# A change to a kernel

A Trainium2 kernel in Tile for eight cores. Each change is traced through the code before it is run; then its result is given, and at the end why.

## The inputs

From the reference program:

~~~python
D_MODEL = 1024
BATCH = 1
SEQ = 1024
DEPTH = 1
CHUNK = 64
Q_BLOCK = 128
MEM_LEN = 256
POOL_WIDTH = D_MODEL
POOL_WINDOWS = (2, 4, 8, 16)
POOL_GROUPS = len(POOL_WINDOWS)
POOL_GROUP_DIM = POOL_WIDTH // POOL_GROUPS
DIFF_HEADS = 8
DIFF_HEAD_DIM = 64
DIFF_WIDTH = DIFF_HEADS * 2 * DIFF_HEAD_DIM
LAMBDA_INIT_BASE = 0.8
LAMBDA_INIT_AMP = 0.6
LAMBDA_INIT_RATE = 0.3
REL_BUCKETS = 32
REL_MAX_DIST = 128
CROSS_HEADS = 4
CROSS_HEAD_DIM = D_MODEL // CROSS_HEADS
D_FF = 4 * D_MODEL
IN_WIDTH = POOL_WIDTH + 3 * DIFF_WIDTH
EPS = 1e-6
NEG_INF = -1e30
kernel_name = "hybrid_pool_diffattn_gated_encoder"
_drawn_inputs = setup_float32
def setup_float32(seed: int = 0) -> dict:
    key = jax.random.key(0)
    ks = jax.random.split(key, 32)
    f32 = jnp.float32
    def nrm(k, shape, fan_in):
        return jax.random.normal(k, shape, f32) * (fan_in ** -0.5)
    def gain(k, shape):
        return 1.0 + 0.05 * jax.random.normal(k, shape, f32)
    L = DEPTH
    return {
        "x": jax.random.normal(ks[0], (BATCH, SEQ, D_MODEL), f32),
        "mem": jax.random.normal(ks[1], (BATCH, MEM_LEN, D_MODEL), f32),
        "norm_mix_g": gain(ks[2], (L, D_MODEL)),
        "w_in": nrm(ks[3], (L, D_MODEL, IN_WIDTH), D_MODEL),
        "w_pool_group": nrm(ks[4], (L, POOL_GROUPS, POOL_GROUP_DIM, POOL_GROUP_DIM), POOL_GROUP_DIM),
        "pool_scale": gain(ks[5], (L, POOL_WIDTH)),
        "w_a_proj": nrm(ks[6], (L, POOL_WIDTH, D_MODEL), POOL_WIDTH),
        "lambda_q1": 0.1 * jax.random.normal(ks[7], (L, DIFF_HEAD_DIM), f32),
        "lambda_k1": 0.1 * jax.random.normal(ks[8], (L, DIFF_HEAD_DIM), f32),
        "lambda_q2": 0.1 * jax.random.normal(ks[9], (L, DIFF_HEAD_DIM), f32),
        "lambda_k2": 0.1 * jax.random.normal(ks[10], (L, DIFF_HEAD_DIM), f32),
        "subln_g": gain(ks[11], (L, 2 * DIFF_HEAD_DIM)),
        "rel_bias": 0.1 * jax.random.normal(ks[12], (REL_BUCKETS, DIFF_HEADS), f32),
        "w_b_proj": nrm(ks[13], (L, DIFF_WIDTH, D_MODEL), DIFF_WIDTH),
        "w_gate": nrm(ks[14], (L, D_MODEL, 2 * D_MODEL), D_MODEL),
        "b_gate": 0.01 * jax.random.normal(ks[15], (L, 2 * D_MODEL), f32),
        "w_out": nrm(ks[16], (L, D_MODEL, D_MODEL), D_MODEL),
        "norm_cross_g": gain(ks[17], (L, D_MODEL)),
        "norm_mem_g": gain(ks[18], (L, D_MODEL)),
        "w_cq": nrm(ks[19], (L, D_MODEL, D_MODEL), D_MODEL),
        "w_ckv": nrm(ks[20], (L, D_MODEL, 2 * D_MODEL), D_MODEL),
        "w_co": nrm(ks[21], (L, D_MODEL, D_MODEL), D_MODEL),
        "norm_mlp_g": gain(ks[22], (L, D_MODEL)),
        "w_ff1": nrm(ks[23], (L, D_MODEL, D_FF), D_MODEL),
        "w_ff2": nrm(ks[24], (L, D_FF, D_MODEL), D_FF),
        "final_norm_g": gain(ks[25], (D_MODEL,)),
    }
def setup_float32(seed=0):
    import zlib
    import numpy as np
    out = dict(_drawn_inputs(seed))
    spreads = {}
    factors = {'lambda_k1': 200.0,
     'lambda_q2': 8.0,
     'lambda_k2': 8.0,
     'subln_g': 2.698,
     'b_gate': 8.0,
     'norm_cross_g': 8.0,
     'norm_mem_g': 8.0,
     'lambda_q1': 64.0,
     'norm_mlp_g': 6.488}
    for name, (base, spread) in spreads.items():
        noise = np.random.default_rng([zlib.crc32(name.encode()), seed]).standard_normal(out[name].shape)
        drawn = base * np.exp(spread * noise) if base else spread * noise
        out[name] = __import__('jax').numpy.asarray(drawn.astype(out[name].dtype))
    for name, factor in factors.items():
        out[name] = (out[name] * factor).astype(out[name].dtype)
    return out
def setup_inputs():
    return {k: jnp.asarray(v).astype(jnp.bfloat16) for k, v in setup_float32(0).items()}
~~~

## The kernel

This version passes the check below. Parts that the changes do not touch are left out, as marked.

~~~python
import numpy as np
import concourse.bass as bass
from concourse import mybir
from concourse.replica_groups import get_cc_xor_peer_info
AX = ("core_a", "core_b", "hbm")
BF = mybir.dt.bfloat16
F16 = mybir.dt.float16
F32 = mybir.dt.float32
AF = mybir.ActivationFunctionType
ALU = mybir.AluOpType
XAX = mybir.AxisListType.X
EPS = 1e-6
def input_shard_spec():
    return {
        "x": (None, AX, None),
        "rel_bias": (None, AX),
        "mem": (None, "hbm", None),
        "w_cq": (None, None, ("core_a", "core_b")),
        "w_co": (None, ("core_a", "core_b"), None),
        "w_ff1": (None, None, "hbm"),
        "w_ff2": (None, "hbm", None),
    }
def _bucket(rel):
    edges = [(1, 1), (2, 2), (3, 3), (4, 4), (5, 5), (6, 6), (7, 7), (8, 8), (12, 9), (16, 10),
             (23, 11), (32, 12), (46, 13), (64, 14), (91, 15)]
    n, b = abs(rel), 0
    for lo, v in edges:
        if n >= lo:
            b = v
    return b + (16 if rel > 0 else 0)
def _onehot():
    oh = np.zeros((32, 512), np.float16)
    for j in range(383):
        oh[_bucket(j - 255), j] += 1.0
        oh[15, j] -= 1.0
    return oh
# ... lines 37 to 51 left out
def kernel(tc, ins, outs):
    nc = tc.nc
    out = outs[0]
    V, S, T, P, SP = nc.vector, nc.scalar, nc.tensor, nc.gpsimd, nc.sync
# ... lines 56 to 62 left out
    def bcast(ap2d, n, parts=128):
        return bass.AP(ap2d.tensor, ap2d.offset, [[0, parts], [1, n]])
    def act(o, i, f=AF.Copy, **k):
        return S.activation(o, i, f, **k)
    def powr(o, ms, eps):
        act(o, ms, AF.Ln, bias=eps)
        act(o, o, AF.Exp, scale=-0.5)
    from contextlib import ExitStack
    es = ExitStack()
    with es:
        es.enter_context(tc.manual_schedule(engines={mybir.EngineType.SP}))
        W = es.enter_context(tc.sbuf_pool(name="W", bufs=6))
        K = es.enter_context(tc.sbuf_pool(name="K", bufs=1))
        dram = es.enter_context(tc.tile_pool(name="dram", bufs=1, space=bass.MemoryType.DRAM))
        S.preload_act_table_set("natural_log_exp_and_others")
        ident = K.tile([128, 128], F16, name="ident")
        identb = K.tile([128, 128], BF, name="identb")
        onesb = K.tile([128, 128], BF, name="onesb")
        V.memset(onesb[:], 1.0)
        epsc = K.tile([128, 1], F32, name="epsc")
        V.memset(epsc[:], EPS)
        rows = K.tile([64, 128], BF, name="rows")
        gT = K.tile([128, 64], F32, name="gT")
        xoT = K.tile([128, 8, 128], BF, name="xoT")
        poolA = K.tile([128, 8, 128], F16, name="poolA")
        gateA = K.tile([128, 16, 128], F16, name="gateA")
        oA = K.tile([128, 8, 128], F16, name="oA")
        gfB = K.tile([128, 1024], BF, name="gfB")
        pg = K.tile([128, 8, 256], BF, name="pg")
        tT = K.tile([128, 8, 128], F16, name="tT")
        ya = K.tile([128, 8, 128], F16, name="ya")
        xT = W.tile([128, 2, 8, 4, 128], F16, name="xT", tag="W")
        wa = W.tile([128, 8, 1024], BF, name="wa", tag="W")
        wb = W.tile([128, 8, 1024], BF, name="wb", tag="W")
        wo = W.tile([128, 8, 1024], BF, name="wo", tag="W")
        Ga = W.tile([128, 8, 8, 128], F16, name="Ga", tag="W")
        Va = W.tile([128, 8, 1024], F16, name="Va", tag="W")
        pss = ExitStack()
        psS = pss.enter_context(tc.psum_pool(name="psS", bufs=1))
        def mmt(shape=(128, 512), dt=F32):
            return psS.tile(list(shape), dt, name="mm", tag="mm", bufs=2)
        def dense_T(w, rhs, h):
            pt = mmt((128, 4, 128))
            for j in range(4):
                c0 = (h * 4 + j) * 128
                for d in range(8):
                    T.matmul(pt[:, j, :], lhsT=w[:, d, c0:c0 + 128], rhs=rhs[:, d, :], start=(d == 0), stop=(d == 7))
            return pt
        def load_ff1(j):
            SP.dma_start(f1[j][:], ins["w_ff1"][0, :, j * 1024:(j + 1) * 1024].rearrange("(t p) c -> p t c", p=128))
        with tc.sbuf_pool(name="A", bufs=1) as A:
            wst = A.tile([128, 4, 8, 128], BF, name="wst")
            wg = A.tile([128, 2, 8, 128], BF, name="wg")
            wc = A.tile([128, 8, 768], BF, name="wc")
            wco = A.tile([128, 2, 1024], BF, name="wco")
            wcqT = A.tile([128, 2, 1024], BF, name="wcqT")
            xo = A.tile([128, 1024], BF, name="xo")
            mem = A.tile([128, 1024], BF, name="mem")
            xoN = A.tile([128, 8, 128], F16, name="xoN", tag="t1")
            mnT = A.tile([128, 8, 128], F16, name="mnT", tag="t2")
            ckT = A.tile([128, 2, 128], F16, name="ckT")
            cvT = A.tile([128, 2, 128], F16, name="cvT")
            Gr = A.tile([128, 8, 128], F16, name="Gr")
            Vr = A.tile([128, 1024], F16, name="Vr")
            pm = A.tile([128, 384], F16, name="pm")
            Bm = A.tile([128, 256], BF, name="Bm")
            qT = A.tile([128, 1024], F16, name="qT")
            kT = A.tile([128, 1024], F16, name="kT")
            vu = A.tile([128, 8, 256], F16, name="vu")
            gateT = A.tile([128, 2, 8, 128], F16, name="gateT")
            oS = A.tile([128, 8, 128], F32, name="oS")
            oSS = A.tile([128, 8], F32, name="oSS")
# ... lines 135 to 137 left out
            def wslice(c):
                return w_in[0, :, bass.ds(pid * 128 + ((1, 2, 3, 0)[c] * 1024), 128)].rearrange("(t p) c -> p t c", p=128)
            def row_load(eng, i, nm):
                eng.dma_start(rows[i * 8:(i + 1) * 8, :], ins[nm][0, :].rearrange("(t p) -> t p", p=128))
            relb = A.tile([32, 1], BF, name="relb")
            ohs = A.tile([32, 512], F16, name="ohs")
# ... lines 144 to 158 left out
            lv = A.tile([128, 4, 64], BF, name="lv")
            for i, nm in enumerate(("lambda_q1", "lambda_k1", "lambda_q2", "lambda_k2")):
                SP.dma_start(lv[:, i, :], bcast(ins[nm][0:1, :], 64))
            fp = psS.tile([128, 512], F32, name="fp", tag="po")
            rbB = A.tile([32, 128], BF, name="rbB")
            V.tensor_copy(rbB[:], relb[:, 0:1].to_broadcast([32, 128]))
            T.matmul(fp[:], lhsT=rbB[:], rhs=ohs[:], start=True, stop=True)
            Fs = A.tile([128, 512], BF, name="Fs", tag="on")
            V.tensor_copy(Fs[:], fp[:])
            fd = dram.tile([128, 512], BF, name="fd")
            S.dma_start(fd[:], Fs[:])
            fda = fd[:]
            def tok_norm(src, dstT, gcol, jk, name, on_act, sent=None):
                ss = A.tile([128, 4], F32, name=name + "s")
                if sent is not None:
                    V.scalar_tensor_tensor(jk[:, 0:512], src[:, 0:512], 1.0 / 1024, src[:, 0:512], ALU.mult, ALU.mult, accum_out=ss[:, 2:3])
                    act(jk[:, 512:1024], src[:, 512:1024], AF.Square, scale=1.0 / 32, accum_out=ss[:, 3:4])
                    V.tensor_tensor(ss[:, 0:1], ss[:, 2:3], ss[:, 3:4], ALU.add)
                elif on_act:
                    act(jk, src[:], AF.Square, scale=1.0 / 32, accum_out=ss[:, 0:1])
                else:
                    V.scalar_tensor_tensor(jk, src[:], 1.0 / 1024, src[:], ALU.mult, ALU.mult, accum_out=ss[:, 0:1])
                powr(ss[:, 1:2], ss[:, 0:1], epsc[:, 0:1])
                xn = A.tile([128, 1024], F16, name="xn", tag="xn", bufs=2)
                V.tensor_scalar(xn[:], src[:], ss[:, 1:2], None, ALU.mult)
                for h in range(2):
                    pt = mmt((128, 4, 128), F16)
                    for d in range(4):
                        T.transpose(pt[:, d, :], xn[:, (h * 4 + d) * 128:(h * 4 + d + 1) * 128], ident[:])
                    if h and sent is not None:
                        for d in range(4):
                            act(dstT[:, h * 4 + d, :], pt[:, d, :], scale=gT[:, gcol + h * 4 + d:gcol + h * 4 + d + 1])
                    else:
                        V.tensor_tensor(dstT[:, h * 4:(h + 1) * 4, :], pt[:], gT[:, gcol + h * 4:gcol + h * 4 + 4].unsqueeze(2).to_broadcast([128, 4, 128]), ALU.mult)
                    if sent is not None:
                        sent(h)
            V.tensor_copy(identb[:], ident[:])
            rp = psS.tile([128, 8], BF, name="rp", tag="po")
# ... lines 197 to 199 left out
            def x_send(h):
                xinc.append(cc.remote_dma_broadcast_einops(xT[:, h].rearrange("p r t f -> p r (t f)"),
                                                           xoN[:, h * 4:(h + 1) * 4, :].rearrange("p t f -> p (t f)"),
                                                           remote_sem=cc.sems[5 + h], repeat="R p f -> S p R f"))
            tok_norm(xo, xoN, 0, wcqT[:, 0, :], "x", False, x_send)
            with tc.issue_after(cc.last_trigger.ins):
                P.memset(mem[0:1, 0:1], 0.0)
            SP.dma_start(mem[:], ins["mem"][0])
            hh = pid // 2
            SP.dma_start(wc[:, :, 0:256], ins["w_ckv"][0, :, bass.ds(hh * 256, 256)].rearrange("(t p) c -> p t c", p=128))
# ... lines 210 to 216 left out
            for j in range(2):
                SP.dma_start(wg[:, j], ins["w_gate"][0, :, bass.ds(pid * 128 + j * 1024, 128)].rearrange("(t p) c -> p t c", p=128))
            SP.dma_start(pg[:], ins["w_pool_group"][0].rearrange("g (t p) c -> p (g t) c", p=128))
            for w_, nm in ((wa, "w_a_proj"), (wb, "w_b_proj"), (wo, "w_out")):
                SP.dma_start(w_[:], ins[nm][0].rearrange("(t p) c -> p t c", p=128))
            SP.dma_start(gfB[:], bcast(ins["final_norm_g"][:], 1024))
            for h in range(2):
                cc.wait_inc(cc.sems[5 + h], xinc[h], acquire=[xT[:, h]])
            rp2 = psS.tile([128, 64], BF, name="rp2", tag="po")
            T.transpose(rp2[:, 0:43], rows[0:43, :], identb[0:43, 0:43])
            V.tensor_copy(gT[:, 8:43], rp2[:, 8:43])
            V.tensor_scalar(gT[:, 16:24], gT[:, 16:24], 1.0 / 16.0, None, ALU.mult)
            V.tensor_scalar(gT[:, 42:43], gT[:, 42:43], 0.8, None, ALU.mult)
            P.dma_start(pm[:], pm_c[bass.ds(pid * 128, 128), :])
            wu = mmt()
            for _ in range(8):
                T.matmul(wu[:], lhsT=ident[:], rhs=wst[:, 0, 0:4, :], start=True, stop=True)
            ls = A.tile([128, 8], F32, name="ls")
            lj = A.tile([128, 64], F32, name="lj")
            for i in range(2):
                V.tensor_tensor(lj[:], lv[:, 2 * i, :], lv[:, 2 * i + 1, :], ALU.mult)
                V.tensor_reduce(ls[:, i:i + 1], lj[:], XAX, ALU.add)
            act(ls[:, 2:4], ls[:, 0:2], AF.Exp)
            V.tensor_tensor(ls[:, 4:5], ls[:, 3:4], ls[:, 2:3], ALU.subtract)
            V.tensor_scalar(ls[:, 4:5], ls[:, 4:5], -0.2, None, ALU.add)
            nlam = ls[:, 4:5]
            qk = [psS.tile([128, 1024], F32, name="sp", tag="sp", bufs=2) for _ in range(2)]
            for dh in range(2):
                for hf, c in ((1, 1), (0, 1), (1, 0), (0, 0)):
                    for d in range(dh * 4, dh * 4 + 4):
                        T.matmul(qk[c][:, hf * 512:(hf + 1) * 512].rearrange("p (a b) -> p a b", a=4), lhsT=wst[:, c, d, :],
                                 rhs=xT[:, dh, hf * 4:(hf + 1) * 4, d % 4, :], start=(d == 0), stop=(d == 7))
            V.tensor_copy(kT[:, 512:1024], qk[1][:, 512:1024])
            act(kT[:, 0:512], qk[1][:, 0:512])
            act(qT[:, 512:1024], qk[0][:, 512:1024], scale=0.125)
            V.tensor_scalar(qT[:, 0:512], qk[0][:, 0:512], 0.125, None, ALU.mult)
            incs = {}
            def arrive(i, t):
                cc.wait_inc(cc.sems[i], incs[i], acquire=[t])
            def a2a(i, dst, src):
                incs[i] = cc.remote_dma_broadcast_einops(dst, src, remote_sem=cc.sems[i], rearrange="R p S f -> S p R f")
            def gather(i, dst, src):
                incs[i] = cc.remote_dma_broadcast_einops(dst, src, remote_sem=cc.sems[i], repeat="R p f -> S p R f")
            poolT = A.tile([128, 8, 128], F16, name="poolT", tag="xn", bufs=2)
            oT = A.tile([128, 8, 128], F16, name="oT", tag="t1")
            def gcol(c0):
                return gT[:, c0:c0 + 4].unsqueeze(2).to_broadcast([128, 4, 128])
            def vu_work(t):
                p = []
                def mm():
                    pv = mmt((128, 2, 256))
                    p.append(pv)
                    for j in range(2):
                        for d in range(8):
                            T.matmul(pv[:, j, :].rearrange("p (a c) -> p a c", a=2), lhsT=xT[:, d // 4, t + j, d % 4, :], rhs=wst[:, 2:4, d, :],
                                     start=(d == 0), stop=(d == 7))
                def ev():
                    (act if t % 4 == 0 else V.tensor_copy)(vu[:, t:t + 2, :], p[0][:])
                return mm, ev
            def pool_work(h):
                p = []
                def mm():
                    pp = mmt((128, 4, 128))
                    p.append(pp)
                    for j in range(4):
                        i = h * 4 + j
                        T.matmul(pp[:, j, :], lhsT=vu[:, i, 128:256], rhs=pm[:, 128:256] if i == 0 else pm[:, 0:128], start=True, stop=(i == 0))
                        if i:
                            T.matmul(pp[:, j, :], lhsT=vu[:, i - 1, 128:256], rhs=pm[:, 256:384], start=False, stop=True)
                def ev():
                    act(poolT[:, h * 4:(h + 1) * 4, :], p[0][:])
                return mm, ev
            def gate_work(j, hf):
                p = []
                def mm():
                    pgt = mmt()
                    p.append(pgt)
                    for d in range(8):
                        T.matmul(pgt[:].rearrange("p (a b) -> p a b", a=4), lhsT=wg[:, j, d, :], rhs=xT[:, d // 4, hf * 4:(hf + 1) * 4, d % 4, :], start=(d == 0), stop=(d == 7))
                def ev():
                    th = A.tile([128, 512], F32, name="th", bufs=2)
                    V.tensor_scalar(th[:], p[0][:], gT[:, 40 + j:41 + j], -80.0, ALU.add, ALU.max)
                    act(th[:], th[:], AF.Exp, scale=-1.0)
                    act(th[:], th[:], AF.Ln, bias=1.0)
                    act(gateT[:, j, hf * 4:(hf + 1) * 4, :], th[:].rearrange("p (a b) -> p a b", a=4), AF.Exp, scale=-1.0)
                return mm, ev
            def ckv_work(half):
                p = []
                def mm():
                    pc = mmt((128, 4, 128))
                    p.append(pc)
                    for e in range(2):
                        for d in range(8):
                            T.matmul(pc[:, e, :], lhsT=wc[:, d, half * 256 + e * 128:half * 256 + (e + 1) * 128], rhs=mnT[:, d, :], start=(d == 0), stop=(d == 7))
                def ev():
                    act((ckT, cvT)[half][:], p[0][:, 0:2, :])
                return mm, ev
            def wcq_work(e):
                p = []
                def mm():
                    pt = mmt((128, 1024), BF)
                    p.append(pt)
                    for d in range(8):
                        T.transpose(pt[:, d * 128:(d + 1) * 128], wc[:, d, 512 + e * 128:512 + (e + 1) * 128], identb[:])
                def ev():
                    act(wcqT[:, e, :], p[0][:])
                return mm, ev
            def G_work(h):
                p = []
                def mm():
                    pgm = mmt((128, 4, 128))
                    p.append(pgm)
                    for d in range(4):
                        for e in range(2):
                            dd = h * 4 + d
                            T.matmul(pgm[:, d, :], lhsT=wcqT[:, e, dd * 128:(dd + 1) * 128], rhs=ckT[:, e, :], start=(e == 0), stop=(e == 1))
                def ev():
                    V.tensor_tensor(Gr[:, h * 4:(h + 1) * 4, :], p[0][:], gcol(16 + h * 4), ALU.mult)
                return mm, ev
            def V_work(n):
                p = []
                def mm():
                    pvm = mmt()
                    p.append(pvm)
                    for e in range(2):
                        T.matmul(pvm[:], lhsT=cvT[:, e, :], rhs=wco[:, e, n * 512:(n + 1) * 512], start=(e == 0), stop=(e == 1))
                def ev():
                    act(Vr[:, n * 512:(n + 1) * 512], p[0][:])
                return mm, ev
            def xo_work(h):
                p = []
                def mm():
                    pt = mmt((128, 4, 128), BF)
                    p.append(pt)
                    for d in range(4):
                        T.transpose(pt[:, d, :], xo[:, (h * 4 + d) * 128:(h * 4 + d + 1) * 128], identb[:])
                def ev():
                    act(xoT[:, h * 4:(h + 1) * 4, :], p[0][:])
                return mm, ev
            def group_work(h):
                p = []
                def mm():
                    pt = mmt((128, 4, 128))
                    p.append(pt)
                    for j in range(4):
                        ct = h * 4 + j
                        g, dc = ct // 2, ct % 2
                        for c in range(2):
                            T.matmul(pt[:, j, :], lhsT=pg[:, 2 * g + c, dc * 128:(dc + 1) * 128], rhs=poolA[:, 2 * g + c, :], start=(c == 0), stop=(c == 1))
                def ev():
                    V.tensor_tensor(tT[:, h * 4:(h + 1) * 4, :], p[0][:], gcol(8 + h * 4), ALU.mult)
                return mm, ev
            def ya_work(h):
                p = []
                def mm():
                    p.append(dense_T(wa, tT, h))
                def ev():
                    V.tensor_tensor(ya[:, h * 4:(h + 1) * 4, :], p[0][:], gateA[:, h * 4:(h + 1) * 4, :], ALU.mult)
                return mm, ev
            sS = A.tile([128, 8, 2], F32, name="sS")
            st = {}
            def Sc(i):
                L = 128 * (i + 1)
                both = psS.tile([128, 1024], F32, name="sp", tag="sp", bufs=2) if i < 4 else None
                st[i] = [both, []]
                for m in range(2):
                    sp = both[:, m * 512:(m + 1) * 512] if i < 4 else psS.tile([128, 1024], F32, name="sp", tag="sp", bufs=2)
                    lo = m * 64
                    b0 = max(0, L - 256)
                    for c0 in range(0, L, 512):
                        c1 = min(L, c0 + 512)
                        T.matmul(sp[:, c0:c1], lhsT=qT[lo:lo + 64, i * 128:(i + 1) * 128], rhs=kT[lo:lo + 64, c0:c1], start=True, stop=(c1 <= b0))
                    for blk in range(b0, L, 128):
                        o0 = 256 - (L - blk)
                        last = blk + 128 == L or (blk + 128) % 512 == 0
                        T.matmul(sp[:, blk:blk + 128], lhsT=identb[:], rhs=Bm[:, o0:o0 + 128], start=False, stop=last)
                    st[i][1].append(sp)
            def Mx(i):
                L = 128 * (i + 1)
                mx = A.tile([128, 2], F32, name="mx", bufs=2)
                both, sp = st[i]
                if i < 4:
                    V.tensor_reduce(mx[:], both[:].rearrange("p (m k) -> p m k", m=2)[:, :, 0:L], XAX, ALU.max, negate=True)
                else:
                    for m in range(2):
                        V.tensor_reduce(mx[:, m:m + 1], sp[m][:, 0:L], XAX, ALU.max, negate=True)
                st[i].append(mx)
            def Ex(i):
                L = 128 * (i + 1)
                pp = []
                for m in range(2):
                    p = A.tile([128, 1024], F16, name=f"p{m}", bufs=2)
                    act(p[:, 0:L], st[i][1][m][:, 0:L], AF.Exp, bias=st[i][2][:, m:m + 1], accum_out=sS[:, i, m:m + 1])
                    pp.append(p)
                st[i] = pp
            def St(i):
                L = 128 * (i + 1)
                r = A.tile([128, 2], F32, name="r", bufs=2)
                V.reciprocal(r[:, 0:1], sS[:, i, 1:2])
                V.scalar_tensor_tensor(r[:, 1:2], sS[:, i, 0:1], nlam, r[:, 0:1], ALU.mult, ALU.mult)
                aa = A.tile([128, 1024], BF, name="aa", bufs=2)
                V.scalar_tensor_tensor(aa[:, 0:L], st[i][1][:, 0:L], r[:, 1:2], st[i][0][:, 0:L], ALU.mult, ALU.add)
                st[i] = aa
            def Tr(i):
                at = psS.tile([128, 1024], BF, name="at", tag="at")
                for j in range(i + 1):
                    T.transpose(at[:, j * 128:(j + 1) * 128], st[i][:, j * 128:(j + 1) * 128], identb[:])
                st[i] = at
            def Ae(i, on_act):
                aT = A.tile([128, 1024], BF, name="aT", bufs=2)
                (act if on_act else V.tensor_copy)(aT[:, 0:128 * (i + 1)], st[i][:, 0:128 * (i + 1)])
                st[i] = aT
            def PV(i):
                po = psS.tile([128, 512], F32, name="po", tag="po")
                for j in range(i + 1):
                    T.matmul(po[:, 0:128], lhsT=st[i][:, j * 128:(j + 1) * 128], rhs=vu[:, j, 0:128], start=(j == 0), stop=(j == i))
                st[i] = po
            def Oe(i):
                act(oS[:, i, :], st[i][:, 0:128], AF.Square, scale=128.0 ** -0.5, accum_out=oSS[:, i:i + 1])
                V.tensor_copy(oS[:, i, :], st[i][:, 0:128])
            def finish(lo):
                ep = A.tile([128, 4], F32, name="ep", bufs=2)
                V.scalar_tensor_tensor(ep[:], sS[:, lo:lo + 4, 0], EPS, sS[:, lo:lo + 4, 0], ALU.mult, ALU.mult)
                V.tensor_tensor(oSS[:, lo:lo + 4], oSS[:, lo:lo + 4], ep[:], ALU.add)
                act(oSS[:, lo:lo + 4], oSS[:, lo:lo + 4], AF.Ln)
                act(oSS[:, lo:lo + 4], oSS[:, lo:lo + 4], AF.Exp, scale=-0.5)
                on = A.tile([128, 4, 128], F16, name="on", tag="on")
                V.tensor_tensor(on[:], oS[:, lo:lo + 4, :], oSS[:, lo:lo + 4].unsqueeze(2).to_broadcast([128, 4, 128]), ALU.mult)
                pt = mmt((128, 4, 128), F16)
                for j in range(4):
                    T.transpose(pt[:, j, :], on[:, j, :], ident[:])
                act(oT[:, lo:lo + 4, :], pt[:], scale=gT[:, 42:43])
            vw = [vu_work(t) for t in (0, 2, 4, 6)]
            pw = [pool_work(h) for h in range(2)]
            gw = [[gate_work(j, h) for h in range(2)] for j in range(2)]
            cw = [ckv_work(h) for h in range(2)]
            qw = [wcq_work(h) for h in range(2)]
            Gw = [G_work(h) for h in range(2)]
            Vw = [V_work(h) for h in range(2)]
            xw = [xo_work(h) for h in range(2)]
            rw = [group_work(h) for h in range(2)]
            yw = [ya_work(h) for h in range(2)]
            def both(w):
                w[0]()
                w[1]()
            with tc.manual_schedule(engines={mybir.EngineType.PE, mybir.EngineType.DVE, mybir.EngineType.Activation}):
                Sc(7)
                Mx(7)
                vw[0][0]()
                Ex(7)
                vw[1][0]()
                vw[0][1]()
                vw[1][1]()
                Sc(6)
                St(7)
                vw[2][0]()
                Tr(7)
                Mx(6)
                vw[3][0]()
                vw[2][1]()
                Ae(7, True)
                vw[3][1]()
                Ex(6)
                PV(7)
                Sc(5)
                St(6)
                Oe(7)
                both(pw[0])
                Tr(6)
                both(pw[1])
                Ae(6, True)
                a2a(0, poolA[:], poolT[:])
                Mx(5)
                gw[0][0][0]()
                PV(6)
                Ex(5)
                gw[0][0][1]()
                Oe(6)
                Sc(4)
                St(5)
                gw[0][1][0]()
                Tr(5)
                Mx(4)
                Ae(5, True)
                gw[0][1][1]()
                Ex(4)
                PV(5)
                Oe(5)
                a2a(1, gateA[:, 0:8, :], gateT[:, 0])
                tok_norm(mem, mnT, 24, wcqT[:, 1, :], "m", True)
                Sc(3)
                St(4)
                cw[0][0]()
                Tr(4)
                Mx(3)
                Ae(4, False)
                cw[0][1]()
                cw[1][0]()
                Ex(3)
                cw[1][1]()
                PV(4)
                Oe(4)
                Sc(2)
                St(3)
                both(qw[0])
                Mx(2)
                Tr(3)
                both(qw[1])
                Ae(3, False)
                Ex(2)
                Gw[0][0]()
                PV(3)
                Gw[0][1]()
                Oe(3)
                Sc(1)
                St(2)
                Gw[1][0]()
                Tr(2)
                Mx(1)
                Gw[1][1]()
                gather(2, Ga[:].rearrange("p r t f -> p r (t f)"), Gr[:].rearrange("p t f -> p (t f)"))
                Ae(2, True)
                Ex(1)
                both(Vw[0])
                PV(2)
                both(Vw[1])
                gather(3, Va[:], Vr[:])
                Oe(2)
                Sc(0)
                St(1)
                gw[1][0][0]()
                Mx(0)
                Tr(1)
                Ae(1, False)
                Ex(0)
                gw[1][0][1]()
                PV(1)
                Oe(1)
                St(0)
                finish(4)
                arrive(0, poolA[:])
                gw[1][1][0]()
                Tr(0)
                Ae(0, False)
                gw[1][1][1]()
                a2a(7, gateA[:, 8:16, :], gateT[:, 1])
                PV(0)
                Oe(0)
                both(rw[0])
                both(rw[1])
                both(xw[0])
                finish(0)
                both(xw[1])
                arrive(1, gateA[:, 0:8, :])
                yw[0][0]()
                yw[0][1]()
            ya_fill = lambda h: both(yw[h])
            arrive(2, Ga[:])
            arrive(3, Va[:])
            inc = cc.remote_dma_broadcast_einops(oA[:], oT[:], remote_sem=cc.sems[4], rearrange="R p S f -> S p R f")
            ya_fill(1)
            f1 = [W.tile([128, 8, 1024], BF, name="f1_0", tag="W")]
            f1.append(W.tile([128, 8, 1024], BF, name="f1_1", tag="W"))
            with tc.issue_after(cc.last_trigger.ins):
                P.memset(f1[0][0:1, 0, 0:1], 0.0)
            load_ff1(0)
            load_ff1(1)
            arrive(7, gateA[:, 8:16, :])
            cc.wait_inc(cc.sems[4], inc, acquire=[oA[:]])
            ccs.close()
        pss.close()
        psS = es.enter_context(tc.psum_pool(name="ps2", bufs=4, reuse_waits="tile"))
        def mmt(shape=(128, 512), dt=F32):
            return psS.tile(list(shape), dt, name="mm", tag="mm")
        def acc(shape=(128, 512)):
            return psS.tile(list(shape), F32, name="acc", tag="acc")
        with tc.sbuf_pool(name="B", bufs=1, reuse_waits="tile") as B:
            hx = B.tile([128, 513], F32, name="hx")
            hnm = B.tile([128, 513], F32, name="hnm")
# ... lines 596 to 599 left out
            frec = B.tile([128, 1024], F16, name="frec")
            uall = B.tile([128, 8, 2, 512], F16, name="uall")
            rsall = B.tile([128, 8, 1], F32, name="rsall")
            P.memset(uall[:], 0.0)
            P.memset(rsall[:], 0.0)
            cc2 = es.enter_context(tc.collective(replica_groups=groups, sems=5, shared_outs=[hnm[:], frec[:], uall[:], rsall[:]]))
            PE_ = [mybir.EngineType.Pool]
            def to_mate(dst, src, sem):
                for arm in tc.SwitchCoreId(PE_, n=128):
                    p = get_cc_xor_peer_info(arm.logical, 1)
                    cc2.remote_dma(dst, src, remote_sem=sem, pid=p.peer_pid, routing_id=p.peer_routing_id, dma_engine_mask=p.peer_dma_mask)
                    n = bin(p.peer_dma_mask).count("1")
                cc2.wait_inc(sem, n, acquire=[dst])
            def to_first(dst, src, sem):
                for arm in tc.SwitchCoreId(PE_, n=128):
                    r = arm.logical % 8
                    if r:
                        p = get_cc_xor_peer_info(arm.logical, r)
                        cc2.remote_dma(dst(r), src, remote_sem=sem, pid=p.peer_pid, routing_id=p.peer_routing_id, dma_engine_mask=p.peer_dma_mask)
                    else:
                        P.tensor_copy(dst(0), src)
            def first_arrives(tiles_sems):
                nopt = B.tile([1, 1], F32, name="nopt", bufs=2)
                for arm in tc.SwitchCoreId(PE_, n=128):
                    if arm.logical % 8:
                        P.memset(nopt[:], 0.0)
                    else:
                        tot = sum(bin(get_cc_xor_peer_info(arm.logical + q, q).peer_dma_mask).count("1") for q in range(1, 8))
                        for t, sem in tiles_sems:
                            cc2.wait_inc(sem, tot, acquire=[t])
            f2 = []
            def load_ff2(j):
                t = W.tile([128, 8, 1024], BF, name=f"f2_{j}", tag="W")
                SP.dma_start(t[:], ins["w_ff2"][0, j * 1024:(j + 1) * 1024, :].rearrange("(t p) c -> p t c", p=128))
                f2.append(t)
            def dense_O(w, rhs, h):
                pt = mmt((128, 4, 128))
                for dh in range(2):
                    for j in range(4):
                        c0 = (h * 4 + j) * 128
                        for d in range(dh * 4, dh * 4 + 4):
                            T.matmul(pt[:, j, :], lhsT=w[:, d, c0:c0 + 128], rhs=rhs[:, d, :], start=(j == 0 and d == 0), stop=(j == 3 and d == 7))
                return pt
            mT = B.tile([128, 8, 128], F16, name="mT")
            mt = B.tile([128, 8, 128], F16, name="mt")
# ... lines 645 to 651 left out
            h1 = B.tile([128, 8, 128], F16, name="h1")
            sq = B.tile([128, 8, 128], BF, name="sq")
# ... lines 654 to 659 left out
            def mean_sq(sq, out, p):
                ps = mmt()
                for d in range(8):
                    T.matmul(ps[:, 0:1], lhsT=sq[:, d, :], rhs=onesb[:, 0:1], start=(d == 0), stop=(d == 7))
                act(out, ps[:, 0:1], AF.Ln, scale=1.0 / 1024, bias=epsc[:, 0:1])
                act(out, out, AF.Exp, scale=p)
            rs1 = B.tile([128, 1], F32, name="rs1")
            cmx = B.tile([128, 4], F32, name="cmx")
            csm = B.tile([128, 4], F32, name="csm")
            cp = B.tile([128, 1024], F16, name="cp")
            pT = B.tile([128, 8, 128], F16, name="pT")
# ... lines 671 to 694 left out
            h2 = B.tile([128, 8, 128], F16, name="h2")
            sq2 = B.tile([128, 8, 128], BF, name="sq2", tag="sq")
# ... lines 697 to 702 left out
            fT = B.tile([128, 2, 16, 128], BF, name="fT")
            fo = [[acc() for _ in range(2)] for _ in range(2)]
            def ff1(who, rhs, b):
                pt = dense_O(f1[b // 2], rhs, b % 2)
                rl = B.tile([128, 4, 128], BF, name="rl", bufs=2)
                act(rl[:], pt[:], AF.Relu)
                V.tensor_tensor(fT[:, who, b * 4:(b + 1) * 4, :], rl[:], rl[:], ALU.mult)
            def ff2(who, n, k0, k1):
                for k in range(k0, k1):
                    T.matmul(fo[who][n][:], lhsT=fT[:, who, k, :], rhs=f2[k // 8][:, k % 8, n * 512:(n + 1) * 512],
                             start=(k == 0), stop=(k == 15))
# ... lines 714 to 718 left out
            h2t = B.tile([128, 1024], F16, name="h2t")
# ... lines 720 to 727 left out
            fpart = B.tile([128, 1024], F16, name="fpart")
# ... lines 729 to 732 left out
            h2f = B.tile([128, 1024], F16, name="h2f")
            V.tensor_tensor(h2f[:], h2t[:], frec[:], ALU.add)
            fs = B.tile([128, 4], F32, name="fs")
            fj = B.tile([128, 512], BF, name="fj")
            hf = B.tile([128, 2, 512], F16, name="hf")
            u = [B.tile([128, 512], F16, name=f"u{n}") for n in range(2)]
# ... lines 739 to 751 left out
            oall = B.tile([128, 8, 2, 512], BF, name="oall")
# ... lines 753 to 760 left out
~~~

## The check

Each version is built for the chip and then run in the instruction-level simulator with its race detector on. The run must end, and the outputs must be finite and agree with the reference within bounds. A version can fail by a data race, a semaphore race, a deadlock, NaN or inf, wrong values, a read of memory that it has not written, or a refusal by the build. The simulator fills memory that was never written with NaN and refuses most reads of bytes that still belong to an earlier tile. Tile gives a tile its slot at its first write; tiles of one tag take their slots in the order in which the code first writes them, while other ready work may be reordered; a deadlock over slots is found when the kernel is built.

## Change 1, to the kernel above

~~~diff
--- before.py
+++ after.py
@@ -240,6 +240,12 @@
             V.tensor_tensor(ls[:, 4:5], ls[:, 3:4], ls[:, 2:3], ALU.subtract)
             V.tensor_scalar(ls[:, 4:5], ls[:, 4:5], -0.2, None, ALU.add)
             nlam = ls[:, 4:5]
+            off = ls[:, 6:8]
+            V.scalar_tensor_tensor(ls[:, 5:6], nlam, -1.0, nlam, ALU.mult, ALU.max)
+            V.tensor_scalar(ls[:, 5:6], ls[:, 5:6], 1.0, 64.0, ALU.max, ALU.mult)
+            act(ls[:, 6:7], ls[:, 5:6], AF.Ln)
+            V.tensor_scalar(ls[:, 6:7], ls[:, 6:7], -1.0, None, ALU.mult)
+            V.memset(ls[:, 7:8], -4.1588830833596715)
             qk = [psS.tile([128, 1024], F32, name="sp", tag="sp", bufs=2) for _ in range(2)]
             for dh in range(2):
                 for hf, c in ((1, 1), (0, 1), (1, 0), (0, 0)):
@@ -271,7 +277,7 @@
                             T.matmul(pv[:, j, :].rearrange("p (a c) -> p a c", a=2), lhsT=xT[:, d // 4, t + j, d % 4, :], rhs=wst[:, 2:4, d, :],
                                      start=(d == 0), stop=(d == 7))
                 def ev():
-                    (act if t % 4 == 0 else V.tensor_copy)(vu[:, t:t + 2, :], p[0][:])
+                    (act if t % 6 == 0 else V.tensor_copy)(vu[:, t:t + 2, :], p[0][:])
                 return mm, ev
             def pool_work(h):
                 p = []
@@ -284,22 +290,25 @@
                         if i:
                             T.matmul(pp[:, j, :], lhsT=vu[:, i - 1, 128:256], rhs=pm[:, 256:384], start=False, stop=True)
                 def ev():
-                    act(poolT[:, h * 4:(h + 1) * 4, :], p[0][:])
+                    V.tensor_copy(poolT[:, h * 4:(h + 1) * 4, :], p[0][:])
                 return mm, ev
-            def gate_work(j, hf):
-                p = []
-                def mm():
-                    pgt = mmt()
-                    p.append(pgt)
+            def gate_work(j):
+                th = A.tile([128, 1024], F32, name="th")
+                p = [None, None]
+                def mm(hf):
+                    p[hf] = mmt()
                     for d in range(8):
-                        T.matmul(pgt[:].rearrange("p (a b) -> p a b", a=4), lhsT=wg[:, j, d, :], rhs=xT[:, d // 4, hf * 4:(hf + 1) * 4, d % 4, :], start=(d == 0), stop=(d == 7))
-                def ev():
-                    th = A.tile([128, 512], F32, name="th", bufs=2)
-                    V.tensor_scalar(th[:], p[0][:], gT[:, 40 + j:41 + j], -80.0, ALU.add, ALU.max)
-                    act(th[:], th[:], AF.Exp, scale=-1.0)
-                    act(th[:], th[:], AF.Ln, bias=1.0)
-                    act(gateT[:, j, hf * 4:(hf + 1) * 4, :], th[:].rearrange("p (a b) -> p a b", a=4), AF.Exp, scale=-1.0)
-                return mm, ev
+                        T.matmul(p[hf][:].rearrange("p (a b) -> p a b", a=4), lhsT=wg[:, j, d, :], rhs=xT[:, d // 4, hf * 4:(hf + 1) * 4, d % 4, :], start=(d == 0), stop=(d == 7))
+                def clamp(hf):
+                    V.tensor_scalar(th[:, hf * 512:(hf + 1) * 512], p[hf][:], gT[:, 40 + j:41 + j], -80.0, ALU.add, ALU.max)
+                def sig(k):
+                    if k == 0:
+                        act(th[:], th[:], AF.Exp, scale=-1.0)
+                    elif k == 1:
+                        act(th[:], th[:], AF.Ln, bias=1.0)
+                    else:
+                        act(gateT[:, j], th[:].rearrange("p (a b) -> p a b", a=8), AF.Exp, scale=-1.0)
+                return mm, clamp, sig
             def ckv_work(half):
                 p = []
                 def mm():
@@ -319,7 +328,7 @@
                     for d in range(8):
                         T.transpose(pt[:, d * 128:(d + 1) * 128], wc[:, d, 512 + e * 128:512 + (e + 1) * 128], identb[:])
                 def ev():
-                    act(wcqT[:, e, :], p[0][:])
+                    (act if e == 0 else V.tensor_copy)(wcqT[:, e, :], p[0][:])
                 return mm, ev
             def G_work(h):
                 p = []
@@ -400,6 +409,7 @@
                 else:
                     for m in range(2):
                         V.tensor_reduce(mx[:, m:m + 1], sp[m][:, 0:L], XAX, ALU.max, negate=True)
+                V.tensor_tensor(mx[:], mx[:], off, ALU.add)
                 st[i].append(mx)
             def Ex(i):
                 L = 128 * (i + 1)
@@ -414,16 +424,16 @@
                 r = A.tile([128, 2], F32, name="r", bufs=2)
                 V.reciprocal(r[:, 0:1], sS[:, i, 1:2])
                 V.scalar_tensor_tensor(r[:, 1:2], sS[:, i, 0:1], nlam, r[:, 0:1], ALU.mult, ALU.mult)
-                aa = A.tile([128, 1024], BF, name="aa", bufs=2)
+                aa = A.tile([128, 1024], F16, name="aa", bufs=2)
                 V.scalar_tensor_tensor(aa[:, 0:L], st[i][1][:, 0:L], r[:, 1:2], st[i][0][:, 0:L], ALU.mult, ALU.add)
                 st[i] = aa
             def Tr(i):
-                at = psS.tile([128, 1024], BF, name="at", tag="at")
+                at = psS.tile([128, 1024], F16, name="at", tag="at")
                 for j in range(i + 1):
-                    T.transpose(at[:, j * 128:(j + 1) * 128], st[i][:, j * 128:(j + 1) * 128], identb[:])
+                    T.transpose(at[:, j * 128:(j + 1) * 128], st[i][:, j * 128:(j + 1) * 128], ident[:])
                 st[i] = at
             def Ae(i, on_act):
-                aT = A.tile([128, 1024], BF, name="aT", bufs=2)
+                aT = A.tile([128, 1024], F16, name="aT", bufs=2)
                 (act if on_act else V.tensor_copy)(aT[:, 0:128 * (i + 1)], st[i][:, 0:128 * (i + 1)])
                 st[i] = aT
             def PV(i):
@@ -434,7 +444,8 @@
             def Oe(i):
                 act(oS[:, i, :], st[i][:, 0:128], AF.Square, scale=128.0 ** -0.5, accum_out=oSS[:, i:i + 1])
                 V.tensor_copy(oS[:, i, :], st[i][:, 0:128])
-            def finish(lo):
+            fin = {}
+            def fin_a(lo):
                 ep = A.tile([128, 4], F32, name="ep", bufs=2)
                 V.scalar_tensor_tensor(ep[:], sS[:, lo:lo + 4, 0], EPS, sS[:, lo:lo + 4, 0], ALU.mult, ALU.mult)
                 V.tensor_tensor(oSS[:, lo:lo + 4], oSS[:, lo:lo + 4], ep[:], ALU.add)
@@ -442,13 +453,31 @@
                 act(oSS[:, lo:lo + 4], oSS[:, lo:lo + 4], AF.Exp, scale=-0.5)
                 on = A.tile([128, 4, 128], F16, name="on", tag="on")
                 V.tensor_tensor(on[:], oS[:, lo:lo + 4, :], oSS[:, lo:lo + 4].unsqueeze(2).to_broadcast([128, 4, 128]), ALU.mult)
+                fin[lo] = on
+            def fin_b(lo):
+                pt = psS.tile([128, 4, 128], F16, name="pt", tag="at")
+                for j in range(4):
+                    T.transpose(pt[:, j, :], fin[lo][:, j, :], ident[:])
+                fin[lo] = pt
+            def fin_c(lo):
+                act(oT[:, lo:lo + 4, :], fin[lo][:], scale=gT[:, 42:43])
+            mems = {}
+            def mem_a():
+                ms = A.tile([128, 2], F32, name="ms")
+                act(wcqT[:, 1, :], mem[:], AF.Square, scale=1.0 / 32, accum_out=ms[:, 0:1])
+                powr(ms[:, 1:2], ms[:, 0:1], epsc[:, 0:1])
+                mems[0] = ms
+            def mem_b():
+                xn = A.tile([128, 1024], F16, name="xn", tag="xn", bufs=2)
+                V.tensor_scalar(xn[:], mem[:], mems[0][:, 1:2], None, ALU.mult)
+                mems[1] = xn
+            def mem_c(h):
                 pt = mmt((128, 4, 128), F16)
-                for j in range(4):
-                    T.transpose(pt[:, j, :], on[:, j, :], ident[:])
-                act(oT[:, lo:lo + 4, :], pt[:], scale=gT[:, 42:43])
+                for d in range(4):
+                    T.transpose(pt[:, d, :], mems[1][:, (h * 4 + d) * 128:(h * 4 + d + 1) * 128], ident[:])
+                V.tensor_tensor(mnT[:, h * 4:(h + 1) * 4, :], pt[:], gcol(24 + h * 4), ALU.mult)
             vw = [vu_work(t) for t in (0, 2, 4, 6)]
             pw = [pool_work(h) for h in range(2)]
-            gw = [[gate_work(j, h) for h in range(2)] for j in range(2)]
             cw = [ckv_work(h) for h in range(2)]
             qw = [wcq_work(h) for h in range(2)]
             Gw = [G_work(h) for h in range(2)]
@@ -462,118 +491,133 @@
             with tc.manual_schedule(engines={mybir.EngineType.PE, mybir.EngineType.DVE, mybir.EngineType.Activation}):
                 Sc(7)
                 Mx(7)
+                mem_a()
                 vw[0][0]()
                 Ex(7)
+                mem_b()
                 vw[1][0]()
                 vw[0][1]()
+                St(7)
                 vw[1][1]()
                 Sc(6)
-                St(7)
+                Tr(7)
                 vw[2][0]()
-                Tr(7)
                 Mx(6)
+                Ae(7, True)
+                vw[2][1]()
+                Ex(6)
                 vw[3][0]()
-                vw[2][1]()
-                Ae(7, True)
                 vw[3][1]()
-                Ex(6)
+                St(6)
+                Sc(5)
                 PV(7)
-                Sc(5)
-                St(6)
+                Tr(6)
+                Mx(5)
+                Ae(6, True)
                 Oe(7)
                 both(pw[0])
-                Tr(6)
                 both(pw[1])
-                Ae(6, True)
                 a2a(0, poolA[:], poolT[:])
-                Mx(5)
-                gw[0][0][0]()
                 PV(6)
                 Ex(5)
-                gw[0][0][1]()
                 Oe(6)
+                ga = gate_work(0)
+                ga[0](0)
+                St(5)
                 Sc(4)
-                St(5)
-                gw[0][1][0]()
                 Tr(5)
+                ga[1](0)
+                ga[0](1)
                 Mx(4)
                 Ae(5, True)
-                gw[0][1][1]()
+                ga[1](1)
+                PV(5)
                 Ex(4)
-                PV(5)
                 Oe(5)
+                ga[2](0)
+                mem_c(0)
+                mem_c(1)
+                St(4)
+                Sc(3)
+                Tr(4)
+                cw[0][0]()
+                Mx(3)
+                Ae(4, True)
+                cw[0][1]()
+                PV(4)
+                Ex(3)
+                ga[2](1)
+                Oe(4)
+                cw[1][0]()
+                ga[2](2)
                 a2a(1, gateA[:, 0:8, :], gateT[:, 0])
-                tok_norm(mem, mnT, 24, wcqT[:, 1, :], "m", True)
-                Sc(3)
-                St(4)
-                cw[0][0]()
-                Tr(4)
-                Mx(3)
-                Ae(4, False)
-                cw[0][1]()
-                cw[1][0]()
-                Ex(3)
                 cw[1][1]()
-                PV(4)
-                Oe(4)
+                St(3)
                 Sc(2)
-                St(3)
+                Tr(3)
                 both(qw[0])
                 Mx(2)
-                Tr(3)
+                Ae(3, False)
                 both(qw[1])
-                Ae(3, False)
+                PV(3)
                 Ex(2)
-                Gw[0][0]()
-                PV(3)
-                Gw[0][1]()
                 Oe(3)
+                both(Gw[0])
+                St(2)
                 Sc(1)
-                St(2)
-                Gw[1][0]()
                 Tr(2)
+                both(Gw[1])
+                gather(2, Ga[:].rearrange("p r t f -> p r (t f)"), Gr[:].rearrange("p t f -> p (t f)"))
                 Mx(1)
-                Gw[1][1]()
-                gather(2, Ga[:].rearrange("p r t f -> p r (t f)"), Gr[:].rearrange("p t f -> p (t f)"))
                 Ae(2, True)
+                fin_a(4)
+                PV(2)
                 Ex(1)
+                Oe(2)
                 both(Vw[0])
-                PV(2)
                 both(Vw[1])
                 gather(3, Va[:], Vr[:])
-                Oe(2)
+                St(1)
                 Sc(0)
-                St(1)
-                gw[1][0][0]()
+                Tr(1)
+                arrive(0, poolA[:])
+                both(rw[0])
                 Mx(0)
-                Tr(1)
                 Ae(1, False)
+                both(rw[1])
+                PV(1)
                 Ex(0)
-                gw[1][0][1]()
-                PV(1)
                 Oe(1)
+                fin_b(4)
+                fin_c(4)
                 St(0)
-                finish(4)
-                arrive(0, poolA[:])
-                gw[1][1][0]()
+                gb = gate_work(1)
+                gb[0](0)
                 Tr(0)
                 Ae(0, False)
-                gw[1][1][1]()
-                a2a(7, gateA[:, 8:16, :], gateT[:, 1])
+                gb[1](0)
                 PV(0)
                 Oe(0)
-                both(rw[0])
-                both(rw[1])
+                gb[0](1)
+                fin_a(0)
+                gb[1](1)
                 both(xw[0])
-                finish(0)
-                both(xw[1])
+                fin_b(0)
+                fin_c(0)
+                inc = cc.remote_dma_broadcast_einops(oA[:], oT[:], remote_sem=cc.sems[4], rearrange="R p S f -> S p R f")
+                gb[2](0)
                 arrive(1, gateA[:, 0:8, :])
                 yw[0][0]()
+                gb[2](1)
                 yw[0][1]()
+                gb[2](2)
+                both(xw[1])
+            arrive(2, Ga[:])
+            arrive(3, Va[:])
             ya_fill = lambda h: both(yw[h])
             arrive(2, Ga[:])
             arrive(3, Va[:])
-            inc = cc.remote_dma_broadcast_einops(oA[:], oT[:], remote_sem=cc.sems[4], rearrange="R p S f -> S p R f")
+            a2a(7, gateA[:, 8:16, :], gateT[:, 1])
             ya_fill(1)
             f1 = [W.tile([128, 8, 1024], BF, name="f1_0", tag="W")]
             f1.append(W.tile([128, 8, 1024], BF, name="f1_1", tag="W"))
~~~

### Trace

1. The diff, hunk by hunk.
 - `ls[:, 5:8]` gains values; `off = ls[:, 6:8]`.
 - `vu_work.ev` picks its engine by `t % 6`, `pool_work.ev` moves to DVE, and `wcq_work.ev` for e=1 moves to DVE.
 - `gate_work` takes only `j`; one `th` [128,1024] F32 replaces two [128,512] buffers.
 - `Mx` adds `off`; `aa`, `at` and `aT` become F16, with `ident`.
 - `finish` splits into `fin_a/b/c`, its transposes using PSUM tag `at`. The `tok_norm` call for mem splits into `mem_a/b/c`.
 - The schedule is reordered. The oA send (`sems[4]`) moves earlier and `a2a(7)` moves later. `arrive(2)` and `arrive(3)` are inserted once more after the manual block, above the existing pair.

2. `ls` columns. `ls` is [128,8], so columns 5 to 7 exist. Column 5 becomes max(-nlam, nlam), then max(that, 1)*64; column 6 is its Ln, negated; column 7 is -ln 64. Each is written before `Mx(7)`. The Ln input is at least 64, so no NaN arises. Closed.

3. Does the shift change the result? `Ex` makes p0 with peak 1/(64·max(1,|nlam|)) and p1 with peak 1/64; `sS` holds the sums of the same exponentials. `St` forms p0 + nlam·sS0/sS1·p1, which is sS0 times the true difference for any pair of shifts. `fin_a` adds `EPS*sS0^2` to the mean square, so normalisation cancels sS0.
 Can F16 overflow? sS0 is at most 1024/(64|nlam|), so the second term is at most 16. Can it underflow badly? With a peaked first map and an even second one, an element is about (1/64)/1024 = 1.5e-5. F16 subnormal spacing of 6e-8 gives about 0.2 percent, comparable to bf16. Tolerable.

4. F16 transposes. `at` is F16, `aa` is F16 and `ident` is F16, so the types agree. The Trainium skill states that a transpose writes the input dtype uncast to PSUM; rows are unit step and even. `PV` multiplies F16 `aT` by F16 `vu`. Closed.

5. PSUM tags. `sp` is 2×2 banks, `mm` 2, `at` 1, `po` 1: 8 banks. `fin_b`'s `pt` is 1 KiB against `at`'s 2 KiB, so no growth.
 Tag `at` runs Tr(1), Ae(1), fin_b(4), fin_c(4), Tr(0), Ae(0), fin_b(0): each next write follows, in code order, the read that frees the slot.
 Tag `sp`: Sc(7) takes both slots, Ex(7) frees them before Sc(6); Ex(6) precedes Sc(5), Ex(5) precedes Sc(4), Ex(4) precedes Sc(3). Closed.
 Tag `po`: Oe(7) precedes PV(6), Oe(5) precedes PV(4), Oe(1) precedes PV(0). Closed.

6. Tag `mm`, two slots. Start: vw0 mm, vw1 mm, vw0 ev, vw1 ev, then vw2 mm. Middle: `ga[0](0)`, `ga[1](0)`, `ga[0](1)`, `ga[1](1)`, then `mem_c(0)`. End: `gb[0](0)`, its clamp, `gb[0](1)`, its clamp, `both(xw[0])`, `yw[0][0]`, `yw[0][1]`, `both(xw[1])`. No third tile is written before the evacuation of the one two back. Closed.

7. In-order cycles between PE, ACT and DVE. On ACT, `Ae(7)` now stands before `Ex(6)`. `Ae(7)` needs `Tr(7)`, which on PE follows `Sc(6)`, which needs `Ex(7)`, earlier on ACT. `Ex(6)` needs `Mx(6)` on DVE, which needs `Sc(6)`. No backward edge. vw3's evacuation on ACT follows `Ex(6)` and its matmuls precede `Sc(5)`. `mem_a` on ACT waits for the mem DMA, whose issue depends on the x send. Closed.

8. Tag `xn`, two slots. First writes: x's `xn`, mem's `xn` (`mem_b`), then `poolT`. `poolT` waits for x's `xn`, whose transposes came before. Mem's `xn` keeps the other slot until `mem_c`. Closed.
 `wcqT[:, 1, :]` is scratch in `mem_a` and is properly written by `qw[1]` before `Gw`. `mnT` reads gains at `gcol(24 + h*4)`, columns 24 to 31, as before. `gcol` resolves to the function, since `mem_c` has no parameter of that name.

9. `th` is single and has the same 4 KiB. `gb` first writes it in `gb[1](0)`, after `ga[2](2)` has read it. `gateT[:, j]` is [128,8,128] and matches a=8. `fin_a(4)` follows Oe(4), `fin_a(0)` follows Oe(0), and `fin_b(4)` has read `on` before `fin_a(0)` writes it. Closed.

10. Reads of arrived data. `rw` reads `poolA` after `arrive(0)`; `yw[0]` reads `gateA[:, 0:8]` after `arrive(1)`; `arrive(7)` still follows `a2a(7)`, so `incs[7]` exists. The oA send follows both `fin_c`, and `inc` is defined before its wait. `cc.last_trigger` is now that of `a2a(7)`, so the f1 memset still has a trigger to follow. Closed.

11. The doubled waits. The printed order after the block is `arrive(2, Ga[:])`, `arrive(3, Va[:])`, then `ya_fill = ...`, then `arrive(2, Ga[:])`, `arrive(3, Va[:])` again. `arrive` runs `cc.wait_inc(cc.sems[i], incs[i], acquire=[t])`.
 How many sends feed `sems[2]`? One: `gather(2, ...)`. `sems[3]` likewise has only `gather(3, ...)`. Every other semaphore has one send paired with one wait: 0, 1, 4, 5, 6 and 7.
 With n = `incs[2]`, the first wait accounts for all n increments from the peers. What can the second see? The call is handed an increment, not a level. `to_mate` likewise passes the per-call count `n`, and `first_arrives` the total `tot` of one exchange. Read that way, the second wait needs another n, so 2n in all, or n again after consumption. No printed line sends on `sems[2]` again, so it never comes.

12. Could the second wait be harmless? Only if `wait_inc` compared against an absolute level of n without consuming it. Its body is not printed; the name and argument point to consumption.
 What stands behind it? `a2a(7, ...)` comes next in the code, so `arrive(7)`, the last gate half and `ya_fill(1)` depend on it on every core. All eight cores run the same code, so none supplies extra increments.

13. Weighing. Arithmetic, dtypes, slots and engine orders close. The one fault is the second `arrive(2)`: two waits for one send's increments, met on every schedule. The forecast is a hang at that wait, with a residual chance that the wait is idempotent.

Verdict before the run: it deadlocks (chance of passing: 13 in 100).

### Result

The version deadlocked.

~~~text
concourse.bass_interp.DeadlockException: Deadlock detected!
 Core 3 deadlocked waiting for Sem103 (collective_2_88), sem=16 is_ge 32 in instruction I-5892
 Core 3 deadlocked waiting for Sem103 (collective_2_88), sem=16 is_ge 32 in instruction I-5894
~~~

## Trying a fix

Step 11 found the doubled waits. `sem=16 is_ge 32` fits one send's 8 × 2 increments against two `arrive` announcements of 16, which add up. Core 3's two waiting instructions likely depend on `Ga` or `Va`; the text does not map Sem103 to either, so both repeated calls go.

~~~diff
--- before.py
+++ after.py
@@ -613,6 +613,4 @@
                 gb[2](2)
                 both(xw[1])
-            arrive(2, Ga[:])
-            arrive(3, Va[:])
             ya_fill = lambda h: both(yw[h])
             arrive(2, Ga[:])
~~~

One announcement of 16 now matches the one gather on `sems[2]`, and likewise on `sems[3]`; both still precede every reader of `Ga` and `Va`. The patch adds no tile and no space. What remains is a fault hidden by the stop: the wider F16 use in the attention maps, or the reordered sends and slots. The code order of the `mm`, `at` and `sp` tiles and the bounds on the maps speak for a pass. Chance of passing: 85 in 100.

The patched version passed the check.

The pass confirms that the repeated calls were the fault; which semaphore Sem103 is stays open, and the patched version was not run on a chip. The patch cures the fault and gives up nothing of the change. Deleting the pair below `ya_fill` instead would do as well. "both still precede every reader of `Ga` and `Va`" rests on left-out lines: no printed line reads either tile.

## Why change 1 failed

By default `cc.wait_inc` executes nothing: it declares a gain, and this core's later accesses of the `acquire=` buffer wait for the total. Before the change each gather had one announcement; after it each had two, 32 in all against the 16 increments that one gather brings.

On a chip the same semaphore wait could not be met and the kernel would hang (not run); the Trainium skill lists unsatisfiable waits among the causes of hangs.

The trace in hindsight. The forecast of a deadlock was right. Step 11 decided it: one send each on `sems[2]` and `sems[3]`, and "2n in all".

Step 12 is false: "so `arrive(7)`, the last gate half and `ya_fill(1)` depend on it". `cc.wait_inc` holds no engine; later accesses of `Ga` or `Va` and the end of the kernel wait, and `ya_fill(1)` uses `wa`, `tT`, `gateA` and `ya`.

Step 13 is false: "a hang at that wait". The hang is in later instructions that wait for the announced total. "The one fault is the second `arrive(2)`" is false too: the second `arrive(3)` is the same fault on the other semaphore. Step 7's "now" is wrong as well: `Ae(7, True)` already stood before `Ex(6)` in the kernel before the change, though the order argument there holds.

Steps 11 and 12 rested on a guess about the body of `wait_inc`. The result settles the doubt about an idempotent wait: announcements add up. It also shows that step 12's "the name and argument point to consumption" is false: nothing is consumed, since the semaphore keeps its count. The patched version also supports what steps 2 to 10 conclude, since it keeps all those edits.

To carry over. When a schedule is rearranged around remote sends, count for each semaphore the sends against the `cc.wait_inc` announcements: each announcement raises the total that later accesses of the acquired buffer wait for, so a leftover copy asks for a send that never comes.
